# A change to a kernel

A Trainium2 kernel in raw Bass. Each change is traced through the code before it is run; then its result is given, and at the end why.

## The inputs

From the reference program:

~~~python
D_MODEL = 1024
BATCH = 1
SEQ = 1024
DEPTH = 1
HEAD_DIM = 64
N_ATTN_HEADS = 8
N_KV_HEADS = 2
GQA_GROUP = N_ATTN_HEADS // N_KV_HEADS
ATTN_WIDTH = N_ATTN_HEADS * HEAD_DIM
KV_WIDTH = N_KV_HEADS * HEAD_DIM
N_RWKV_HEADS = 8
RWKV_WIDTH = N_RWKV_HEADS * HEAD_DIM
MIX_WIDTH = ATTN_WIDTH + RWKV_WIDTH
WINDOW = 128
BLOCK = 128
DECAY_LORA = 64
ICLR_LORA = 64
GATE_LORA = 128
RWKV_SHIFT_WIDTH = 3 * RWKV_WIDTH + DECAY_LORA + ICLR_LORA + GATE_LORA
IN_WIDTH = ATTN_WIDTH + 2 * KV_WIDTH + RWKV_SHIFT_WIDTH
D_FF = 4 * D_MODEL
RMS_EPS = 1e-6
GN_EPS = 64e-5
L2_EPS = 1e-12
NEG_INF = -1e30
kernel_name = 'hybrid_swa_sink_alibi_rwkv7_block'
_drawn_inputs = setup_inputs
def setup_inputs(seed: int = 0) -> dict:
    key = jax.random.key(seed)
    ks = jax.random.split(key, 20)
    f32 = jnp.float32
    L = DEPTH
    def nrm(k, shape, scale):
        return jax.random.normal(k, shape, f32) * scale
    return {
        'x': nrm(ks[0], (BATCH, SEQ, D_MODEL), 1.0),
        'attn_norm_g': 1.0 + nrm(ks[1], (L, D_MODEL), 0.02),
        'w_in': nrm(ks[2], (L, D_MODEL, IN_WIDTH), D_MODEL ** -0.5),
        'attn_sinks': nrm(ks[3], (L, N_ATTN_HEADS), 1.0),
        'rwkv_mu': jax.random.uniform(ks[4], (L, RWKV_SHIFT_WIDTH), f32),
        'w0': jax.random.uniform(ks[5], (L, RWKV_WIDTH), f32, -4.0, 0.0),
        'w2': nrm(ks[6], (L, DECAY_LORA, RWKV_WIDTH), 0.5 * DECAY_LORA ** -0.5),
        'a0': nrm(ks[7], (L, RWKV_WIDTH), 0.1),
        'a2': nrm(ks[8], (L, ICLR_LORA, RWKV_WIDTH), ICLR_LORA ** -0.5),
        'g2': nrm(ks[9], (L, GATE_LORA, RWKV_WIDTH), GATE_LORA ** -0.5),
        'k_k': 0.85 + nrm(ks[10], (L, RWKV_WIDTH), 0.02),
        'k_a': 1.0 + nrm(ks[11], (L, RWKV_WIDTH), 0.02),
        'r_k': nrm(ks[12], (L, RWKV_WIDTH), 0.1),
        'ln_x_w': 1.0 + nrm(ks[13], (L, RWKV_WIDTH), 0.02),
        'ln_x_b': nrm(ks[14], (L, RWKV_WIDTH), 0.02),
        'w_out': nrm(ks[15], (L, MIX_WIDTH, D_MODEL), MIX_WIDTH ** -0.5),
        'mlp_norm_g': 1.0 + nrm(ks[16], (L, D_MODEL), 0.02),
        'w_up': nrm(ks[17], (L, D_MODEL, D_FF), D_MODEL ** -0.5),
        'w_down': nrm(ks[18], (L, D_FF, D_MODEL), D_FF ** -0.5),
        'final_norm_g': 1.0 + nrm(ks[19], (D_MODEL,), 0.02),
    }
def setup_inputs(seed=0):
    import zlib
    import numpy as np
    out = dict(_drawn_inputs(seed))
    spreads = {}
    factors = {'attn_norm_g': 3.44,
     'w2': 3.881,
     'a0': 3.799,
     'k_k': 200.0,
     'k_a': 6.749,
     'ln_x_w': 196.383,
     'ln_x_b': 200.0,
     'mlp_norm_g': 15.977,
     'final_norm_g': 23.154,
     'attn_sinks': 64.0}
    for name, (base, spread) in spreads.items():
        noise = np.random.default_rng([zlib.crc32(name.encode()), seed]).standard_normal(out[name].shape)
        drawn = base * np.exp(spread * noise) if base else spread * noise
        out[name] = __import__('jax').numpy.asarray(drawn.astype(out[name].dtype))
    for name, factor in factors.items():
        out[name] = (out[name] * factor).astype(out[name].dtype)
    return out
~~~

## The kernel

This version passes the check below. Parts that the changes do not touch are left out, as marked.

~~~python
from contextlib import ExitStack
import math
import concourse.bass as bass
from concourse import mybir
F32 = mybir.dt.float32
F32R = mybir.dt.float32r
ALU = mybir.AluOpType
ACT = mybir.ActivationFunctionType
AX = mybir.AxisListType
P = 128
SEQ = 1024
D = 1024
KT = D // P
EARLY = 3
LOW_POOL, LOW_V = (0, 4, 6), (1, 2, 3, 5, 7)
HEAD = 64
HEADS = 8
KV = 2
PAIRS = HEADS // 2
CHUNK = 64
TILES = SEQ // P
CHUNKS = P // CHUNK
HALF = 512
D_FF = 4 * D
R0, RK0, RV0, RWA, RG = 0, 4, 8, 12, 13
Q0, K0, V0 = 14, 18, 19
N_IN = 20
N_SHIFT = Q0
N_OUT = 8
GROUPS = 4
UNITS = N_IN + N_OUT + GROUPS * 16
RMS_EPS = 1e-6
GN_EPS = 64e-5
L2_EPS = 1e-12
LOG_DECAY = math.exp(-0.5)
SCALE = HEAD ** -0.5
FAR = 1.0e32
LEVELS = CHUNK.bit_length() - 1
# ... lines 39 to 59 stand in the diff
    for _step, _lag in SCHEDULE:
        if 0 <= _i + _lag < TILES:
            ORDER.append((_step, _i + _lag))
        if _i == TILES - 1 and _step in AFTER:
            ORDER.append(("res", AFTER[_step]))
ORDER += LAST
MAKES = {
# ... lines 67 to 79 stand in the diff
    MAKES[f"tx{_k}"] = [(f"tx{_g}_{_k}", 4 + _g) for _g in range(2)]
    MAKES[f"z{_k}"] = [(f"z{_g}_{_k}", 2 + _g) for _g in range(2)]
del MAKES["tx1"]
BANK = {name: b for makes in MAKES.values() for name, b in makes}
BANK_USES = {b: [(name, t) for step, t in ORDER for name, to in MAKES.get(step, ()) if to == b] for b in range(8)}
USE = {use: i for uses in BANK_USES.values() for i, use in enumerate(uses)}
READER = {
    "lora_w": ("xw0", 1, 1), "lora_a": ("aa0", 1, 1), "ss": ("ssm", 1, 1), "rnT": ("rnT", 1, 1), "rx": ("kk", 1, 1),
    "bonus": ("bonus", 1, 1), "res_a": ("res", 2, 1), "res_b": ("res", 2, 2),
    "tr_a": ("A_tok", 1, 1), "tr_b": ("B_tok", 1, 1), "tr_k": ("K_tok", 1, 1), "tr_v": ("V_tok", 1, 1),
    "vt": ("va_tok", 1, 1), "o": ("o", 1, 1), "oT": ("oT", 1, 1), "lv": ("LV", 1, 1), "wg0": ("WG0", 1, 1),
    "wg1": ("WG1", 1, 1), "rq": ("QT", 1, 1), "yy": ("yc", 1, 1), "gate": ("yn5", 1, 1), "outT": ("rw", 1, 1),
}
for _i, _n in enumerate(("00", "10", "01", "11")):
    READER["sc" + _n] = ("sc", 8, 2 * _i + 2)
    READER["pt" + _n] = ("pT", 4, _i + 1)
for _g in range(2):
    READER[f"lab{_g}"] = ("LT", 2, _g + 1)
    READER[f"lak{_g}"] = ("LakT", 2, _g + 1)
    READER[f"mrb{_g}"] = ("MrbT", 2, _g + 1)
    READER[f"mrk{_g}"] = ("MrkR", 2, _g + 1)
    READER[f"xt{_g}"] = ("X", 2 * (LEVELS - 1), _g + 1)
    READER[f"c{_g}"] = ("phi", 4, 2 * _g + 2)
    READER[f"st{_g}"] = ("state", 2, _g + 1)
    for _k in range(1, LEVELS):
        READER[f"y{_g}_{_k}"] = ("IY", 2 * (LEVELS - 1), 2 * (_k - 1) + _g + 1)
        READER[f"z{_g}_{_k}"] = ("X", 2 * (LEVELS - 1), 2 * _k + _g + 1)
        READER[f"tx{_g}_{_k}"] = ("XT", 2 * (LEVELS - 1), 2 * (_k - 2) + _g + 1)
    READER[f"z{_g}_{LEVELS - 1}"] = ("XT", 2 * (LEVELS - 1), 2 * (LEVELS - 2) + _g + 1)
def build(nc, x, w_all, vec, sinks, w2a2, g2, ln_w, ln_b, fin_g, out):
    with ExitStack() as ctx:
        def sb(name, shape, dt=F32):
            return ctx.enter_context(nc.sbuf_tensor(name, shape, dt))
        vecs = sb("vecs", [P, N_VEC])
        ident = sb("ident", [P, P])
        ones = sb("ones", [P, P])
        w_raw = [sb(f"w_raw{i}", [P, KT, P]) for i in range(2)]
        neg_half = sb("neg_half", [P, 8])
        BASE = -(-nc.sbuf_base // 64) * 64
        TOP = nc.sbuf_usable_end // 64 * 64
        KB4 = 4 * SEQ
        class Region:
            def __init__(self, base, end=TOP):
                self.at, self.end = base, end
            def __call__(self, name, shape, dt=F32):
                t = nc.alloc_sbuf_tensor_at(name, shape, dt, offset=self.at)
                self.at += -(-4 * math.prod(shape[1:]) // 32) * 32
                assert self.at <= self.end, (name, self.at, self.end)
                return t
# ... lines 129 to 139 left out
        incl = r("incl", [P, P])
# ... lines 141 to 144 left out
        ident64 = r("ident64", [P, HEAD])
# ... lines 146 to 164 left out
        toks = [P, HEADS, HEAD]
# ... lines 166 to 174 left out
        sc = [r(f"sc{i}", [P, 2, 2 * P]) for i in range(4)]
        X = [r(f"X{i}", block) for i in range(2)]
        XT = [r(f"XT{i}", block) for i in range(2)]
        rq = r("rq", block)
        va_tok = [r(f"va_tok{i}", [P, P]) for i in range(2)]
        assert r.at >= BASE + (29 + 2 * EARLY) * KB4
        A_LV = r("A_LV", [P, 3, HEADS, HEAD])
        A_tok, LV = [A_LV[:, i] for i in range(2)], A_LV[:, 2]
        QT = A_LV[:, 2].rearrange("p h d -> p (h d)").rearrange("p (a t) -> p a t", t=P)
        V_tok = [r(f"V_tok{i}", toks) for i in range(2)]
        gs = [r(f"gs{i}", [P, P]) for i in range(2)]
        MrbT = [r(f"MrbT{i}", block) for i in range(2)]
        MrkT = [r(f"MrkT{i}", block) for i in range(2)]
        WG = r("WG", [P, HEADS, 2, HEAD])
# ... lines 189 to 191 left out
        state = [r(f"state{i}", block) for i in range(2)]
        yc, y_sq, bv = r("yc", block), r("y_sq", block), r("bv", toks)
# ... lines 194 to 199 left out
        diag = X[0][:].rearrange("p a b -> p (a b)").rearrange("p (h d) -> p h d", d=HEAD)
# ... lines 201 to 238 left out
        NAMES = """tw gs gg xw0 aa0 xw1 aa1 xw2 aa2 cs dm dp dpe pm pe e1 e2 pc kx ksq ssm rn rnT kk t2 k2 at kka bt kt
            rt rk ah bh kh A_tok B_tok K_tok V_tok bonus va_tok sc mx m nm dsink es p den rden pT o oT
            LT LI0 LI1 MrbT LakT MrkR MrkT XT1_0 XT1_1 XT X IY LV WG0 WG1 rq QT diag phi psi state
            mu yc ysq var rs rstd yn1 yn2 yn3 bv bvb yn5 rw zero res""".split()
# ... lines 243 to 255 left out
        def bank(name):
            return ps[BANK[name]]
# ... lines 258 to 260 left out
        def wait_bank(pe, name, t):
            i = USE[name, t]
            if i:
                wait_read(pe, *BANK_USES[BANK[name]][i - 1])
        def wait_full(eng, name, t):
            eng.wait_ge(bank_full[BANK[name]], USE[name, t] + 1)
        def filled(name):
            return bank_full[BANK[name]]
        def tile(t):
            return slice(t * P, (t + 1) * P)
        def slot(g, i):
            return 2 * (2 * (g // 2) + i) + g % 2
        def halves(ap, g):
            return ap[HEAD * g:HEAD * (g + 1)]
# ... lines 275 to 290 left out
        def _(sp):
# ... lines 292 to 314 left out
            sp.wait_ge(done["gs"], TILES)
# ... lines 316 to 328 left out
        def _(act):
            def A(o, i, f=ACT.Copy, **kw):
                return nc.scalar.activation(o, i, f, **kw)
            def need(name, n):
                if n > 0:
                    act.wait_ge(done[name], n)
# ... lines 335 to 373 left out
            def lora(t):
# ... lines 375 to 378 left out
            def gs_(t):
                if t > 1:
                    wait_full(act, "gate", t - 2)
                A(gs[t % 2][:], zT[:, RG, tile(t)], ACT.Tanh, scale=0.5).then_inc(done["gs"], 1)
            def sig(t):
# ... lines 384 to 387 left out
            def norm_T(t):
                wait_full(act, "rnT", t)
                A(rn_T, bank("rnT")[0:HEADS, 0:P]).then_inc(done["rnT"], 1)
            def exps(t):
# ... lines 392 to 408 left out
            def tr_kv(t):
                b = t % 2
                if t > 1:
                    need("bv", t - 1)
# ... lines 413 to 420 left out
                A(va_tok[b][:], bank("vt")[:, 0:P]).then_inc(done["va_tok"], 1)
            def probs(t):
# ... lines 423 to 427 left out
                for g in range(4):
                    for i in range(2):
                        c = slot(g, i)
                        A(sc[g][:, i, lo:], sc[g][:, i, lo:], ACT.Exp, bias=nm[:, c:c + 1], scale=SCALE,
                          accum_out=sums[:, c:c + 1]).then_inc(done["p"], 1)
            def probs_T(t):
                first, by = (1, 2) if t == 0 else (0, 1)
                for g, name in enumerate(("pt00", "pt10", "pt01", "pt11")):
                    wait_full(act, name, t)
                    A(view(sc[g][:].rearrange("p a b -> p (a b)"), 4)[:, first::by, :],
                      view(bank(name)[:], 4)[:, first::by, :]).then_inc(done["pT"], 1)
            def o_T(t):
                wait_full(act, "oT", t)
                A(zT[:, Q0:Q0 + PAIRS, tile(t)], view(bank("oT")[:], PAIRS)).then_inc(done["oT"], 1)
            def mrk(t):
                wait_full(act, "mrk0", t)
                if t:
                    wait_full(act, "yy", t - 1)
                for g in range(2):
                    wait_full(act, f"mrk{g}", t)
                    A(MrkT[g][:], view(bank(f"mrk{g}")[:], PAIRS)).then_inc(done["MrkR"], 1)
            def xt(t):
                need("phi", 4 * t)
                for g in range(2):
                    wait_full(act, f"xt{g}", t)
                    A(X[g][:], view(bank(f"xt{g}")[:], PAIRS)).then_inc(done["X"], 1)
            def lv(t):
                wait_full(act, "lv", t)
                A(LV, view(bank("lv")[:], HEADS)).then_inc(done["LV"], 1)
# ... lines 457 to 469 left out
            def wg(t):
# ... lines 471 to 473 left out
            def c_(t):
                need("state", 2 * t)
                for c in range(CHUNKS):
                    wait_full(act, f"c{c}", t)
                    for g in range(2):
                        src = halves(view(bank(f"c{c}")[:], PAIRS), g)[:, :, HEAD:]
                        A(halves(psi[c], g)[:, :, HEAD * g:HEAD * (g + 1)], src).then_inc(done["psi"], 1)
            def bv_(t):
                need("yc", t + 1)
                need("var", t)
                A(y_sq[:], yc[:], ACT.Square).then_inc(done["ysq"], 1)
            def out_T(t):
                wait_full(act, "outT", t)
                A(zT[:, R0:R0 + PAIRS, tile(t)], view(bank("outT")[:], PAIRS)).then_inc(done["rw"], 1)
            def split_mixed(k):
                A(u_hi[:, k, :], mixed(k)).then_inc(o_hi_ok, 1)
            def split_a(_):
                wait_full(act, "st0", TILES - 1)
                need("phi", 4 * TILES)
                need("oT", TILES)
# ... lines 494 to 496 left out
            def out_b(_):
                need("rw", TILES)
                need("state", 2 * TILES)
# ... lines 500 to 503 left out
            run({"proj": proj, "shifted": shifted, "mix": mix, "split_a": split_a, "out_b": out_b,
                 "tanh": tanh, "lora": lora, "gs": gs_, "sig": sig, "rnT": norm_T, "exps": exps, "dpe": dpe,
                 "tr_ab": tr_ab, "tr_kv": tr_kv, "p": probs, "pt": probs_T, "oT": o_T, "mrk": mrk, "xt": xt,
                 "lv": lv, "wg": wg, "c": c_, "bv": bv_, "outT": out_T}
# ... lines 508 to 561 left out
        def _(pool):
# ... lines 563 to 587 left out
            def chunk_masks():
                for mask, first in ((strict, -1), (incl, 0)):
# ... lines 590 to 602 left out
            def other_constants():
# ... lines 604 to 611 left out
                select(view(head_up[:], HEADS), [[-1, HEADS], [0, HEAD]], 0, 1, 0.0, ALU.is_equal)
                step(G.tensor_tensor(ident64[:], ident[:, 0:HEAD], ident[:, HEAD:P], ALU.add))
# ... lines 614 to 638 left out
            def need(name, n):
                if n > 0:
                    pool.wait_ge(done[name], n)
# ... lines 642 to 648 left out
            def mix(_):
                pool.wait_ge(dve_read, 2 * N_IN)
                for i in range(2):
                    for tns in (phi[i], psi[i], state[i]):
# ... lines 653 to 659 left out
            def li(t):
# ... lines 661 to 664 left out
                need("QT", t)
                TT(per_chunk(rq[:]), per_chunk(rt[:]), spread(pm[t % 2][:], CHUNK)).then_inc(done["rq"], 1)
            def cum(t):
# ... lines 668 to 671 left out
            def gs_(t):
                need("gs", t + 1)
                G.tensor_scalar(gs[t % 2][:], gs[t % 2][:], 0.5, 0.5, ALU.mult, ALU.add).then_inc(done["gg"], 1)
            def exps(t):
# ... lines 676 to 700 left out
            def mrk_m(t):
                for g in range(2):
                    need("MrkR", 2 * t + g + 1)
                    TT(MrkT[g][:], MrkT[g][:], across(incl[:], PAIRS)).then_inc(done["MrkT"], 1)
            def z5(t):
                wait_full(pool, f"tx0_{LEVELS - 1}", t)
                need("pc", t + 1)
                TT(diag, across(ident64[:], 2 * PAIRS), spread(pc[t % 2][:], HEAD)).then_inc(done["diag"], 1)
            def bv_(t):
# ... lines 710 to 712 left out
                TT(bv[:], V_tok[t % 2][:], spread(bonus[t % 2][:], HEAD)).then_inc(done["bv"], 1)
                need("bv", t + 1)
                TT(bv[:], bv[:], view(lnb_s[:], HEADS), ALU.add).then_inc(done["bvb"], 1)
            def var(t):
# ... lines 717 to 721 left out
            def split_a(_):
# ... lines 723 to 729 left out
            run({"proj": proj, "shifted": shifted, "mix": mix, "split_a": split_a, "out_b": out_b, "tanh": tanh, "li": li, "cum": cum, "gs": gs_, "exps": exps, "dpe": dpe, "abk": abk, "hats": hats,
                 "mrk_m": mrk_m, f"z{LEVELS - 1}": z5, "bv": bv_, "var": var})
# ... lines 732 to 754 left out
        def _(dve):
            V = nc.vector
            def need(name, n):
                if n > 0:
                    dve.wait_ge(done[name], n)
# ... lines 760 to 818 left out
            def lora(t):
# ... lines 820 to 824 left out
            def ssq(t):
                wait_full(dve, "ss", t)
                if t:
                    wait_full(dve, "rnT", t - 1)
                V.tensor_scalar(rn8[:], bank("ss")[:, 0:HEADS], L2_EPS ** 2, None, ALU.max).then_inc(done["ssm"], 1)
            def cum(t):
# ... lines 831 to 837 left out
            def mid(t):
# ... lines 839 to 844 left out
            def rx(t):
                need("kx", t + 1)
                wait_full(dve, "rx", t)
                TT(kk[:], kk[:], view(bank("rx")[:], PAIRS)).then_inc(done["kk"], 1)
# ... lines 849 to 873 left out
            def scores(groups):
                def biased(t):
                    lo = P if t == 0 else 0
                    if t:
                        wait_full(dve, "oT", t - 1)
                    need("rden", t)
                    for g, name in groups:
                        wait_full(dve, name, t)
                        for i in range(2):
                            head = 2 * (g // 2) + i + PAIRS * (g % 2)
                            slope = 2.0 ** -(head + 1)
                            V.scalar_tensor_tensor(out=sc[g][:, i, lo:], in0=dist[:, lo:], scalar=-slope / SCALE,
                                                   in1=bank(name)[:, 2 * P * i + lo:2 * P * (i + 1)],
                                                   op0=ALU.mult, op1=ALU.add).then_inc(done["sc"], 1)
                        need("sc", 8 * t + 2 * g + 2)
                        V.tensor_reduce(mx[:, slot(g, 0):slot(g, 1) + 1:2], sc[g][:, :, lo:], AX.X, ALU.max)\
# ... lines 890 to 907 left out
            def o_(t):
                wait_full(dve, "o", t)
                need("rden", t + 1)
                TT(view(sc[0][:].rearrange("p a b -> p (a b)"), HEADS), view(bank("o")[:], HEADS), spread(den[:], HEAD))\
                    .then_inc(done["o"], 1)
            def masked(name, dst, mask, key):
                def evacuate(t):
                    if t and name == "mrb":
                        wait_full(dve, "yy", t - 1)
                    for g in range(2):
                        n = f"{name}{g}"
                        wait_full(dve, n, t)
                        TT(dst[g][:], view(bank(n)[:], PAIRS), across(mask[:], PAIRS)).then_inc(done[key], 1)
                return evacuate
            def li(t):
# ... lines 923 to 933 left out
            def wg(t):
# ... lines 935 to 937 left out
            def rq_(t):
                wait_full(dve, "rq", t)
                need("rq", t + 1)
                TT(QT[:], view(bank("rq")[:], PAIRS), rq[:], ALU.add).then_inc(done["QT"], 1)
            def c_(t):
                need("diag", t + 1)
                dg = diag.rearrange("p (a c) d -> p a c d", c=CHUNKS)
                for c in range(CHUNKS):
                    need("psi", 4 * t + 2 * c + 2)
                    for g in range(2):
                        TT(halves(phi[c], g)[:, :, HEAD * g:HEAD * (g + 1)],
                           halves(view(bank(f"c{c}")[:], PAIRS), g)[:, :, 0:HEAD], halves(dg, g)[:, :, c, :],
                           ALU.add).then_inc(done["phi"], 1)
            def advance(c):
                def new_state(t):
                    wait_full(dve, f"st{c}", t)
                    need("psi", 4 * t + 2 * c + 2)
                    if c:
                        wait_full(dve, "yy", t)
                    elif t:
                        wait_full(dve, "st1", t - 1)
                    TT(state[1 - c][:], view(bank(f"st{c}")[:], PAIRS), psi[c][:], ALU.add).then_inc(done["state"], 1)
                return new_state
            yh = view(yc[:].rearrange("p a b -> p (a b)"), HEADS)
            def mu_(t):
                wait_full(dve, "yy", t)
                V.tensor_reduce(mu8[:], view(bank("yy")[:], HEADS), AX.X, ALU.add).then_inc(done["mu"], 1)
                need("mu", t + 1)
                if t:
                    wait_full(dve, "outT", t - 1)
                V.scalar_tensor_tensor(out=yh, in0=spread(mu8[:], HEAD), scalar=-1.0 / HEAD,
                                       in1=view(bank("yy")[:], HEADS), op0=ALU.mult, op1=ALU.add).then_inc(done["yc"], 1)
            def var_(t):
                need("ysq", t + 1)
                V.tensor_reduce(var8[:], view(y_sq[:].rearrange("p a b -> p (a b)"), HEADS), AX.X, ALU.add)\
                    .then_inc(done["var"], 1)
                need("var", t + 1)
                V.tensor_scalar(var8[:], var8[:], 1.0 / HEAD, GN_EPS, ALU.mult, ALU.add).then_inc(done["rs"], 1)
            def yn(t):
                need("rstd", t + 1)
                TT(yh, yh, spread(rstd8[:], HEAD)).then_inc(done["yn1"], 1)
                need("yn1", t + 1)
                TT(yc[:], yc[:], view(lnw_s[:], PAIRS)).then_inc(done["yn2"], 1)
            def gate_(t):
                need("yn2", t + 1)
                need("bvb", t + 1)
                TT(yh, yh, bv[:], ALU.add).then_inc(done["yn3"], 1)
                need("yn3", t + 1)
                wait_full(dve, "gate", t)
                TT(yc[:], yc[:], view(bank("gate")[:], PAIRS)).then_inc(done["yn5"], 1)
            def residual(i):
                need("V_tok", TILES)
                for j, name in enumerate(("res_a", "res_b")):
                    wait_full(dve, name, i)
                    V.tensor_copy(x2[:, 4 * j:4 * j + 4, tile(i)], view(bank(name)[:], 4)).then_inc(done["res"], 1)
            def low_part(k):
                dve.wait_ge(o_hi_ok, k + 1)
                TT(u_lo[:, k, :], mixed(k), u_hi[:, k, :].bitcast(F32), ALU.subtract).then_inc(o_lo_v, 1)
            def split_a(_):
                for k in LOW_V:
                    if k < EARLY:
                        low_part(k)
            def out_b(_):
                for k in LOW_V:
                    if k >= EARLY:
                        low_part(k)
            run({"proj": proj, "mix": mix, "split_a": split_a, "out_b": out_b, "yg": gate_,
# ... lines 1005 to 1011 stand in the diff
            need("res", 2 * TILES)
            for j in range(N_OUT):
                for h in range(2):
                    n = N_IN + j
                    dve.wait_ge(proj_full, 2 * n + h + 1)
                    o = x2[:, j, h * HALF:(h + 1) * HALF]
                    V.tensor_tensor(o, o, ps[2 * (n % 2) + h][:], ALU.add).then_inc(dve_read, 1)
                dve.wait_ge(x2_sq, j + 1)
                if j:
                    dve.wait_ge(x2_acc, j)
                    V.tensor_tensor(acc3[:], acc3[:], sq3[j % 2][:], ALU.add).then_inc(x2_acc, 1)
                else:
                    V.tensor_copy(acc3[:], sq3[0][:]).then_inc(x2_acc, 1)
            dve.wait_ge(ss3_full, 1)
            V.tensor_copy(rs8[:], ps[4][:, 0:TILES]).then_inc(ss3_full, 1)
            dve.wait_ge(ss3_full, 2)
            factors(2, rs8, view(sq3[1][:], TILES))
            copy_factors(2, rs3b)
            dve.wait_ge(rs_ok, 4)
            with dve.Fori(0, GROUPS) as g:
                with dve.Fori(0, 4) as i:
                    for p in range(2):
                        e = 8 * g + 2 * i + p
                        dve.wait_ge(act_read, 2 * e + 2)
                        V.tensor_tensor(u_r[p][:], u_r[p][:], rs3b[:], ALU.mult).then_inc(u_scaled, 1)
                with dve.Fori(0, 4) as i:
                    for p in range(2):
                        n = U_UP + 16 * g + 8 + 2 * i + p
                        for h in range(2):
                            dve.wait_ge(proj_full, 2 * n + h + 1)
                            o = x2[:, bass.ds(2 * i + p, 1), h * HALF:(h + 1) * HALF]
                            V.tensor_tensor(o, o, ps[2 * p + h][:].unsqueeze(1), ALU.add)\
                                .then_inc(dve_read, 1)
            dve.wait_ge(fin_in, 16)
            for i in range(TILES):
                c = slice(i, i + 1)
                dve.wait_ge(fin_sq, 2 * i + 2)
                V.tensor_tensor(rs5[:, c], ss5[:, 2 * i:2 * i + 1], ss5[:, 2 * i + 1:2 * i + 2], ALU.add).then_inc(fin_rs, 1)
                dve.wait_ge(fin_rs, 2 * i + 1)
                V.tensor_scalar(rs5[:, c], rs5[:, c], 1.0 / D, RMS_EPS, ALU.mult, ALU.add).then_inc(fin_rs, 1)
                dve.wait_ge(fin_root, i + 1)
                for j in range(2):
                    f = 2 * TILES + 2 * i + j
                    V.scalar_tensor_tensor(out=o_s[i][:, j * HALF:(j + 1) * HALF], in0=ps[4 + f % 4][:],
                                           scalar=rs5[:, c], in1=fg_s[:, j * HALF:(j + 1) * HALF],
                                           op0=ALU.mult, op1=ALU.mult).then_inc(fin_y, 1)
        @block_.tensor
        def _(pe):
            M = nc.tensor.matmul
            def need(name, n):
                if n > 0:
                    pe.wait_ge(done[name], n)
# ... lines 1064 to 1071 left out
            def unit(m, p, hi, lo, ready=lambda k: None, apart=False, blocks=range(KT)):
# ... lines 1073 to 1075 left out
                for part in ((0,), (1,)) if apart else ((0, 1),):
                    for k in blocks:
                        ready((k, part[0]) if apart else k)
                        for s, (w, a) in enumerate(((w_hi, hi), (w_hi, lo), (w_lo, hi))):
                            for h in part:
                                o = M(ps[2 * p + h][:], w[p][:, k, :], a[:, k, h * HALF:(h + 1) * HALF],
# ... lines 1082 to 1093 left out
            def spread_factors(n, diagonal):
                pe.wait_ge(rs_diag, n)
                for h in range(2):
                    M(ps[4 + h][:], ones[:], diagonal[:, h * HALF:(h + 1) * HALF], start=True, stop=True)\
# ... lines 1098 to 1116 left out
            def four(name, t, f):
# ... lines 1118 to 1120 left out
                o.then_inc(filled(name), 1)
            def heads(name, t, f):
                wait_bank(pe, name, t)
                for h in range(HEADS):
                    o = f(bank(name)[:, h * HEAD:(h + 1) * HEAD], h, *divmod(h, 2))
                o.then_inc(filled(name), 1)
            def product(to, w, m):
                return M(to, w, m, start=True, stop=True)
            def turned(to, src):
                return nc.tensor.transpose(to, src, ident[:])
            def lora(t):
                need("tw", t + 1)
                four("lora_w", t, lambda to, a: product(to, w2a2_s[0:64, a * P:(a + 1) * P], tw[0:64, :]))
                four("lora_a", t, lambda to, a: product(to, w2a2_s[64:P, a * P:(a + 1) * P], zT[64:P, RWA, tile(t)]))
            def ssq(t):
                need("ksq", t + 1)
                wait_bank(pe, "ss", t)
                for a in range(PAIRS):
                    o = product(bank("ss")[:, 2 * a:2 * a + 2], k2[:, a, :], pair_sel[:])
                o.then_inc(filled("ss"), 1)
            def norm_T(t):
                need("rn", t + 1)
                wait_bank(pe, "rnT", t)
                turned(bank("rnT")[0:HEADS, 0:P], rn8[:]).then_inc(filled("rnT"), 1)
            def rx(t):
                need("rnT", t + 1)
                four("rx", t, lambda to, a: product(to, head_up[0:HEADS, a * P:(a + 1) * P], rn_T))
            def tr_ab(t):
                need("ah", t + 1)
                four("tr_a", t, lambda to, a: turned(to, cs[:, a, :]))
                need("bh", t + 1)
                four("tr_b", t, lambda to, a: turned(to, dm[:, a, :]))
            def tr_kv(t):
                need("kh", t + 1)
                four("tr_k", t, lambda to, a: turned(to, e2[:, a, :]))
                four("tr_v", t, lambda to, a: turned(to, zT[:, RV0 + a, tile(t)]))
                need("rk", t + 1)
                wait_bank(pe, "bonus", t)
                for a in range(PAIRS):
                    o = product(bank("bonus")[:, 2 * a:2 * a + 2], e1[:, a, :], rk_w[:, a, :])
                o.then_inc(filled("bonus"), 1)
                wait_bank(pe, "vt", t)
                turned(bank("vt")[:, 0:P], zT[:, V0, tile(t)]).then_inc(filled("vt"), 1)
            def attend(groups):
                def queries_keys(t):
                    lo = P if t == 0 else 0
                    for g, name in groups:
                        wait_bank(pe, name, t)
                        par = g % 2
                        for i in range(2):
                            o = product(bank(name)[:, 2 * P * i + lo:2 * P * (i + 1)],
                                        halves(zT, par)[:, Q0 + 2 * (g // 2) + i, tile(t)],
                                        halves(zT, par)[:, K0, t * P - P + lo:t * P + P])
                        o.then_inc(filled(name), 1)
                return queries_keys
            def probs_T(t):
                for g, name in enumerate(("pt00", "pt10", "pt01", "pt11")):
                    need("p", 8 * t + 2 * g + 2)
                    wait_bank(pe, name, t)
                    for i in range(2):
                        for k in range(1 if t == 0 else 0, 2):
# ... lines 1182 to 1200 stand in the diff
                four("oT", t, lambda to, a: turned(to, o_tok[:, a, :]))
            def scores(name, keys, queries, *ready):
                def keys_queries(t):
                    for r in ready:
                        need(r, t + 1)
                    for g in range(2):
                        wait_bank(pe, f"{name}{g}", t)
                    for a in range(PAIRS):
                        for g in range(2):
                            o = product(bank(f"{name}{g}")[:, a * P:(a + 1) * P], halves(keys, g)[:, a, :],
                                        halves(queries, g)[:, a, :])
                            if a == PAIRS - 1:
                                o.then_inc(filled(f"{name}{g}"), 1)
                return keys_queries
            def xt(t):
                for g in range(2):
                    need(f"XT1_{g}", t + 1)
                    four(f"xt{g}", t, lambda to, a: turned(to, XT[g][:, a, :]))
            def lv(t):
                need("LakT", 2 * t + 2)
                need("V_tok", t + 1)
                heads("lv", t, lambda to, h, a, g: product(to, LakT[g][:, a, :], V_tok[t % 2][:, h, :]))
            turns = 2 * (LEVELS - 1)
            def y(k):
                def level_y(t):
                    for g in range(2):
                        if k == 1:
                            need(f"LI{g}", t + 1)
                        need("X", turns * t + 2 * (k - 1) + g + 1)
                        four(f"y{g}_{k}", t, lambda to, a: product(to, LT[g][:, a, :], X[g][:, a, :]))
                return level_y
            def tx(k):
                def turn_x(t):
                    for g in range(2):
                        four(f"tx{g}_{k}", t, lambda to, a: turned(to, X[g][:, a, :]))
                return turn_x
            def z(k):
                def level_z(t):
                    for g in range(2):
                        need("IY", turns * t + 2 * (k - 1) + g + 1)
                        if k > 1:
                            need("XT", turns * t + 2 * (k - 2) + g + 1)
                        if k < LEVELS - 1:
                            four(f"z{g}_{k}", t, lambda to, a: product(to, XT[g][:, a, :], IY[g][:, a, :]))
                        else:
                            four(f"z{g}_{k}", t, lambda to, a: product(to, IY[g][:, a, :], XT[g][:, a, :]))
                return level_z
            def wg(t):
                need("XT", turns * (t + 1))
                need("A_tok", t + 1)
                need("LV", t + 1)
                b = t % 2
                for i in range(2):
                    four(f"wg{i}", t, lambda to, j: product(
                        to, XT[j % 2][:, (PAIRS * i + j) // 2, :], A_LV[:, b::2 - b, PAIRS * i + j, :]))
            def rq_(t):
                need("WG0", t + 1)
                need("MrbT", 2 * t + 2)
                wait_bank(pe, "rq", t)
                for h in range(HEADS):
                    if h == PAIRS:
                        need("WG1", t + 1)
                    a, g = divmod(h, 2)
                    o = product(halves(bank("rq"), g)[:, a * P:(a + 1) * P], W_s[:, h, :], MrbT[g][:, a, :])
                o.then_inc(filled("rq"), 1)
            def c_(t):
                b = t % 2
                need("B_tok", t + 1)
                need("K_tok", t + 1)
                for c in range(CHUNKS):
                    wait_bank(pe, f"c{c}", t)
                    for h in range(HEADS):
                        a, g = divmod(h, 2)
                        to = halves(bank(f"c{c}"), g)[:, a * P:(a + 1) * P]
                        row = slice(c * CHUNK, (c + 1) * CHUNK)
                        product(to[:, 0:HEAD], W_s[row, h, :], B_tok[b][row, h, :])
                        M(to[:, HEAD:], B_tok[b][row, h, :], G_s[row, h, :], start=True, stop=False)
                        o = M(to[:, HEAD:], K_tok[b][row, h, :], V_tok[b][row, h, :], start=False, stop=True)
                    o.then_inc(filled(f"c{c}"), 1)
            def advance(c):
                def next_state(t):
                    need("phi", 4 * t + 2 * c + 2)
# ... lines 1283 to 1295 stand in the diff
                          skip_group_check=True)
                    for g in range(2):
                        h = 2 * a + g
# ... lines 1299 to 1305 stand in the diff
                product(bank("gate")[:], gs[t % 2][:], g2_s[:]).then_inc(filled("gate"), 1)
            def out_T(t):
                need("yn5", t + 1)
                four("outT", t, lambda to, a: turned(to, yc[:, a, :]))
            def residual(i):
                pe.wait_ge(x_in[i % 2], 16 * (TILES // 2 + i // 2 + 1))
                for j, name in enumerate(("res_a", "res_b")):
                    four(name, i, lambda to, a: turned(to, xs3[i % 2][:, (4 * j + a) * P:(4 * j + a + 1) * P]))
            def mixed_ready(k):
                if k in LOW_V:
                    pe.wait_ge(o_lo_v, LOW_V.index(k) + 1)
                else:
                    pe.wait_ge(o_lo_ok, LOW_POOL.index(k) + 1)
            def out_a(_):
                for b in range(2):
                    wait_read(pe, *BANK_USES[b][-1])
                unit(N_IN // 2, 0, u_hi, u_lo, mixed_ready, blocks=range(EARLY))
            def out_b(_):
                unit(N_IN // 2, 0, u_hi, u_lo, mixed_ready, blocks=range(EARLY, KT))
# ... lines 1325 to 1335 stand in the diff
                wait_read(pe, *uses[-1])
            unit(N_IN // 2, 1, u_hi, u_lo)
            with pe.Fori(1, N_OUT // 2) as i:
                for p in range(2):
                    pe.wait_ge(dve_read, 2 * N_IN + 4 * i + 2 * p - 2)
                    unit(N_IN // 2 + i, p, u_hi, u_lo)
            def block_ready(k):
                pe.wait_ge(n_lo_ok, k + 1)
            def up(g, first=False):
                for p in range(2):
                    pe.wait_ge(dve_read, 2 * (N_IN + N_OUT + 8 * g) - 2 * (1 - p))
                    if first:
                        unit(U_UP // 2, p, n_hi, n_lo, block_ready)
                        if p == 0:
                            pe.wait_ge(x2_acc, N_OUT)
                            for i in range(TILES):
                                o = M(ps[4][:, i:i + 1], acc3[:, tile(i)], ones[:, 0:1], start=True, stop=True)
                            o.then_inc(ss3_full, 1)
                        else:
                            spread_factors(2, sq3[1])
                    else:
                        unit(U_UP // 2 + 8 * g, p, n_hi, n_lo)
                with pe.Fori(1, 4) as i:
                    for p in range(2):
                        pe.wait_ge(act_read, 2 * (8 * g + 2 * i + p - 1))
                        unit(U_UP // 2 + 8 * g + i, p, n_hi, n_lo)
            def down(g):
                def inside_ready(k):
                    if k == 0 or k == KT - 1:
                        pe.wait_ge(u_lo_ok, 8 * g + (KT if k else KT - 1))
                with pe.Fori(0, 4) as i:
                    for p in range(2):
                        pe.wait_ge(act_read, 2 * (8 * g + 8) - 2 * (1 - p))
                        pe.wait_ge(dve_read, 2 * (N_IN + N_OUT + 8 * g + 2 * i + p - 1))
                        unit(U_UP // 2 + 8 * g + 4 + i, p, u_hi, u_lo, inside_ready)
            up(0, first=True)
            down(0)
            with pe.Fori(1, GROUPS) as g:
                up(g)
                down(g)
            pe.wait_ge(dve_read, 2 * (N_IN + N_OUT + 8 * GROUPS))
            for i in range(TILES):
                turn(fin_y, lambda k: x2[:, k, tile(i)], i)
def kernel(x, attn_norm_g, w_in, attn_sinks, rwkv_mu, w0, w2, a0, a2, g2, k_k, k_a, r_k,
           ln_x_w, ln_x_b, w_out, mlp_norm_g, w_up, w_down, final_norm_g):
    import numpy as np
    import concourse.bacc as bacc
    from concourse.bass_utils import run_bass_kernel_spmd as run
    def arr(a):
# ... lines 1385 to 1391 left out
    q = wi[:, :512].reshape(D, 2, 4, HEAD).transpose(0, 2, 1, 3).reshape(D, 512)
    wo = np.asarray(w_out)[0]
    o = wo[:512].reshape(2, 4, HEAD, D).transpose(1, 0, 2, 3).reshape(512, D)
# ... lines 1395 to 1415 left out
~~~

## The check

Each version is built for the chip and then run in the instruction-level simulator with its race detector on. The run must end, and the outputs must be finite and agree with the reference within bounds. A version can fail by a data race, a semaphore race, a deadlock, NaN or inf, wrong values, a read of memory that it has not written, or a refusal by the build. The simulator fills memory that was never written with NaN and refuses most reads of bytes that still belong to an earlier tile.

## Change 1, to the kernel above

~~~diff
--- before.py
+++ after.py
@@ -39,21 +39,21 @@
 C_MU, C_W0, C_A0, C_KK, C_KA, C_RK = 0, 14, 18, 22, 26, 30
 C_G1, C_G2, N_VEC = 34, 42, 50
 SCHEDULE = [
-    ("lab", 0), ("li", 0), ("lora", 1), ("lak", 0), ("yy", -1), ("st1", -1), ("mu", -1),
-    ("mrb", 0), ("sig", 1), ("ssq", 1), ("mrk", 0), ("bv", -1), ("xt", 0), ("pt", 0), ("lv", 0),
-    ("y1", 0), ("o", 0), ("var", -1), ("cum", 1), ("z1", 0),
-    ("y2", 0), ("tx2", 0), ("rnT", 1), ("oT", 0), ("mid", 1), ("mrk_m", 0), ("yn", -1), ("z2", 0),
-    ("y3", 0), ("tx3", 0), ("rx", 1), ("gate", -1), ("yg", -1), ("exps", 1), ("gs", 1), ("z3", 0),
+    ("lab", 0), ("yy0", -1), ("li", 0), ("lora", 1), ("yy1", -1), ("lak", 0), ("yy2", -1), ("mrb", 0), ("yy3", -1),
+    ("st1", -1), ("mu", -1), ("mrb_m", 0), ("sig", 1), ("ssq", 1), ("mrk", 0), ("bv", -1), ("xt", 0), ("pt", 0), ("lv", 0),
+    ("y1", 0), ("o_a", 0), ("var", -1), ("cum", 1), ("z1", 0), ("o_b", 0),
+    ("y2", 0), ("tx2", 0), ("rnT", 1), ("o", 0), ("mid", 1), ("mrk_m", 0), ("yn", -1), ("z2", 0),
+    ("y3", 0), ("tx3", 0), ("oT", 0), ("rx", 1), ("gate", -1), ("yg", -1), ("exps", 1), ("gs", 1), ("z3", 0),
     ("y4", 0), ("tx4", 0), ("outT", -1), ("dpe", 1), ("sc_a", 1), ("abk", 1), ("z4", 0),
     ("y5", 0), ("tx5", 0), ("sc_b", 1), ("hats", 1), ("z5", 0),
     ("wg", 0), ("tr_ab", 1), ("tanh", 2), ("rq", 0), ("c", 0), ("tr_kv", 1), ("st0", 0), ("p", 1), ("den", 1),
 ]
-AFTER = {"y2": 0, "z2": 1, "y3": 2, "z3": 3, "y4": 4, "z4": 5, "y5": 6, "wg": 7}
+AFTER = {"mrk_m": 0, "z2": 1, "y3": 2, "z3": 3, "y4": 4, "z4": 5, "y5": 6, "wg": 7}
 FIRST = [("proj", Q0), ("shifted", 0), ("tanh", 0), ("lora", 0), ("sig", 0), ("proj", Q0 + 1), ("ssq", 0), ("cum", 0), ("proj", Q0 + 2),
          ("rnT", 0), ("mid", 0), ("exps", 0), ("proj", Q0 + 3), ("rx", 0), ("dpe", 0), ("proj", K0), ("proj", V0),
          ("mix", 0), ("abk", 0), ("tanh", 1), ("sc_a", 0), ("hats", 0), ("gs", 0), ("sc_b", 0), ("tr_ab", 0),
          ("tr_kv", 0), ("p", 0), ("den", 0)]
-LAST = [("split_a", 0), ("yy", TILES - 1), ("st1", TILES - 1), ("mu", TILES - 1), ("bv", TILES - 1), ("gate", TILES - 1),
+LAST = [("split_a", 0)] + [(f"yy{_a}", TILES - 1) for _a in range(PAIRS)] + [ ("st1", TILES - 1), ("mu", TILES - 1), ("bv", TILES - 1), ("gate", TILES - 1),
         ("var", TILES - 1), ("yn", TILES - 1), ("yg", TILES - 1), ("out_a", 0), ("outT", TILES - 1), ("out_b", 0)]
 ORDER = list(FIRST)
 for _i in range(TILES):
@@ -67,13 +67,13 @@
     "lora": [("lora_w", 6), ("lora_a", 7)], "ssq": [("ss", 6)], "rnT": [("rnT", 6)], "rx": [("rx", 6)],
     "tr_ab": [("tr_a", 6), ("tr_b", 7)], "tr_kv": [("tr_k", 6), ("tr_v", 7), ("bonus", 6), ("vt", 7)],
     "sc_a": [("sc00", 6), ("sc10", 7)], "sc_b": [("sc01", 6), ("sc11", 7)],
-    "pt": [("pt00", 6), ("pt10", 7), ("pt01", 6), ("pt11", 7)], "o": [("o", 6)], "oT": [("oT", 7)],
+    "pt": [("pt00", 6), ("pt10", 7), ("pt01", 6), ("pt11", 7)], "o_a": [("o", 6)], "oT": [("oT", 7)],
     "lab": [("lab0", 0), ("lab1", 1)], "lak": [("lak0", 4), ("lak1", 5)],
     "mrb": [("mrb0", 0), ("mrb1", 1)], "mrk": [("mrk0", 4), ("mrk1", 5)],
     "xt": [("xt0", 0), ("xt1", 1)], "lv": [("lv", 4)],
     "wg": [("wg0", 2), ("wg1", 3)], "rq": [("rq", 0)], "c": [("c0", 4), ("c1", 5)],
     "res": [("res_a", 6), ("res_b", 7)],
-    "st0": [("st0", 2)], "st1": [("st1", 2)], "yy": [("yy", 3)], "gate": [("gate", 7)], "outT": [("outT", 7)],
+    "st0": [("st0", 2)], "st1": [("st1", 2)], "yy0": [("yy", 3)], "gate": [("gate", 7)], "outT": [("outT", 7)],
 }
 for _k in range(1, LEVELS):
     MAKES[f"y{_k}"] = [(f"y{_g}_{_k}", _g) for _g in range(2)]
@@ -1005,7 +1005,7 @@
                  "lora": lora, "ssq": ssq, "cum": cum, "mid": mid, "rx": rx, "res": residual, "abk": abk, "hats": hats,
                  "sc_a": scores([(0, "sc00"), (1, "sc10")]), "sc_b": sc_max, "den": den_, "o": o_,
                  "lab": masked("lab", LT, strict, "LT"), "lak": masked("lak", LakT, strict, "LakT"),
-                 "mrb": masked("mrb", MrbT, incl, "MrbT"), "li": li, "wg": wg, "rq": rq_, "c": c_,
+                 "mrb_m": masked("mrb", MrbT, incl, "MrbT"), "li": li, "wg": wg, "rq": rq_, "c": c_,
                  "st0": advance(0),
                  "st1": advance(1), "mu": mu_, "var": var_, "yn": yn}
                 | {f"y{k}": y(k) for k in range(1, LEVELS)})
@@ -1182,19 +1182,23 @@
                             q = 2 * i + k
                             o = turned(bank(name)[:, q * P:(q + 1) * P], sc[g][:, i, k * P:(k + 1) * P])
                     o.then_inc(filled(name), 1)
-            def o_(t):
-                wait_bank(pe, "o", t)
-                need("va_tok", t + 1)
-                for g in range(4):
-                    need("pT", 4 * t + g + 1)
-                    for i in range(2):
-                        c = slot(g, i)
-                        kv = g % 2
-                        for k in range(1 if t == 0 else 0, 2):
-                            o = M(bank("o")[:, c * HEAD:(c + 1) * HEAD], sc[g][:, i, k * P:(k + 1) * P],
-                                  va_tok[(t - 1 + k) % 2][:, kv * HEAD:(kv + 1) * HEAD],
-                                  start=k == 0 or t == 0, stop=k == 1)
-                o.then_inc(filled("o"), 1)
+            def weighted(groups):
+                def heads_of(t):
+                    if 0 in groups:
+                        wait_bank(pe, "o", t)
+                        need("va_tok", t + 1)
+                    for g in groups:
+                        need("pT", 4 * t + g + 1)
+                        for i in range(2):
+                            c = slot(g, i)
+                            kv = g % 2
+                            for k in range(1 if t == 0 else 0, 2):
+                                o = M(bank("o")[:, c * HEAD:(c + 1) * HEAD], sc[g][:, i, k * P:(k + 1) * P],
+                                      va_tok[(t - 1 + k) % 2][:, kv * HEAD:(kv + 1) * HEAD],
+                                      start=k == 0 or t == 0, stop=k == 1)
+                    if 3 in groups:
+                        o.then_inc(filled("o"), 1)
+                return heads_of
             def o_T(t):
                 need("o", t + 1)
                 o_tok = view(sc[0][:].rearrange("p a b -> p (a b)"), PAIRS)
@@ -1283,13 +1287,14 @@
                     need("state", 2 * t + c)
                     four(f"st{c}", t, lambda to, a: product(to, phi[c][:, a, :], state[c][:, a, :]))
                 return next_state
-            def yy(t):
-                b = t % 2
-                need("QT", t + 1)
-                need("MrkT", 2 * t + 2)
-                need("state", 2 * t + 1)
-                wait_bank(pe, "yy", t)
-                for a in range(PAIRS):
+            def yy(a):
+                def outputs(t):
+                    b = t % 2
+                    if a == 0:
+                        need("QT", t + 1)
+                        need("MrkT", 2 * t + 2)
+                        need("state", 2 * t + 1)
+                        wait_bank(pe, "yy", t)
                     for c in range(CHUNKS):
                         row = slice(c * CHUNK, (c + 1) * CHUNK)
                         M(bank("yy")[row, a * P:(a + 1) * P], QT[:, a, row], state[c][:, a, :], start=True, stop=False,
@@ -1299,7 +1304,9 @@
                         to = bank("yy")[:, h * HEAD:(h + 1) * HEAD]
                         M(to, MrbT[g][:, a, :], G_s[:, h, :], start=False, stop=False, skip_group_check=True)
                         o = M(to, MrkT[g][:, a, :], V_tok[b][:, h, :], start=False, stop=g == 1, skip_group_check=True)
-                o.then_inc(filled("yy"), 1)
+                    if a == PAIRS - 1:
+                        o.then_inc(filled("yy"), 1)
+                return outputs
             def gate_(t):
                 need("gg", t + 1)
                 wait_bank(pe, "gate", t)
@@ -1325,11 +1332,12 @@
             run({"proj": proj, "shifted": shifted, "mix": mix, "out_a": out_a, "out_b": out_b,
                  "lora": lora, "ssq": ssq, "res": residual, "rnT": norm_T, "rx": rx, "tr_ab": tr_ab, "tr_kv": tr_kv,
                  "sc_a": attend([(0, "sc00"), (1, "sc10")]), "sc_b": attend([(2, "sc01"), (3, "sc11")]),
-                 "pt": probs_T, "o": o_, "oT": o_T,
+                 "pt": probs_T, "o_a": weighted((0, 1)), "o_b": weighted((2, 3)), "oT": o_T,
                  "lab": scores("lab", bt, at, "bt", "at"), "lak": scores("lak", kt, at, "kt"),
                  "mrb": scores("mrb", bt, rt, "rt"), "mrk": scores("mrk", kt, rt),
                  "xt": xt, "lv": lv, "wg": wg, "rq": rq_, "c": c_, "st0": advance(0), "st1": advance(1),
-                 "yy": yy, "gate": gate_, "outT": out_T}
+                 "gate": gate_, "outT": out_T}
+                | {f"yy{a}": yy(a) for a in range(PAIRS)}
                 | {f"y{k}": y(k) for k in range(1, LEVELS)} | {f"z{k}": z(k) for k in range(1, LEVELS)}
                 | {f"tx{k}": tx(k) for k in range(2, LEVELS)})
             for uses in BANK_USES.values():
~~~

### Trace

1. Hunks in diff order, without judgement.
- `SCHEDULE`: PE step `yy` becomes `yy0`..`yy3`, mixed with `li`, `lora`, `lak`, `mrb`. DVE gets `mrb_m` after `mu`. PE's `o` becomes `o_a` and `o_b`. DVE's `o` moves behind `rnT`, and `oT` behind `tx3`.
- `AFTER`: `res` 0 moves from `y2` to `mrk_m`. `LAST`: `yy` becomes four steps.
- `MAKES`: bank 6 `o` is keyed on `o_a`, bank 3 `yy` on `yy0`.
- DVE dict: `mrb_m` evacuates banks 0 and 1 into `MrbT`.
- PE `weighted(groups)` fills bank 6; PE `yy(a)` fills bank 3; the PE dict takes the new names.

2. Names. Could a step be lost or run on the wrong engine? PE has `mrb`, `o_a`, `o_b`, `yy0`..`yy3`, `oT`. DVE has `mrb_m` and `o`. The printed entries of the ACT and Pool dicts use none of the renamed keys. `run` itself is left out; the passing schedule already holds steps that only some engines list. `LAST` expands to four `yy` entries at tile 7. Every name has an owner.

3. Bank 3, t=3 finishing in iteration 4. `yy0` runs `wait_bank(pe, "yy", t)`; the preceding use is `wg1` of tile 3, read under `WG1`. Between `yy0` and `yy3` PE fills 6,7 (`lora`), 4,5 (`lak`) and 0,1 (`mrb`), so bank 3 is untouched. The next use is `z1_1`, which waits for `yc`. One increment comes after a=3: `if a == PAIRS - 1`. `USE` has one entry per tile, so counts match.

4. Does splitting break accumulation in bank 3? For each a, two `start=True` matmuls cover rows 0-63 and 64-127, then `MrbT` and `MrkT` products add on columns a*128..a*128+127. The Trainium skill's PSUM page says a first matmul clears written-bits of the whole bank in its quadrants, not the data. Pair a is complete before a+1 starts, as in the old loop, and matmuls between steps go to other banks. Closed.

5. Operands of the late parts of `yy`. `need("QT")`, `need("MrkT")` and `need("state")` sit only at a=0, and PE issues the rest later on the same queue. Could an operand be overwritten meanwhile?
- `MrbT`: PE `mrb(4)` only fills banks 0,1. DVE writes `MrbT` in `mrb_m` after `if t and name == "mrb": wait_full(dve, "yy", t - 1)`, and that semaphore rises after `yy3`.
- `MrkT`: ACT `mrk` has `wait_full(act, "yy", t - 1)`.
- `QT` shares `A_LV[:, 2]` with `LV`. ACT's `lv` waits for bank `lv`, which PE fills after `yy3`; that page says matmuls complete in program order.
- `state[0]`: `advance(1)` waits for `yy`. `state[1]`: `advance(0)` of the next tile waits for `st1` of t-1, issued after `yy3`.
- `G_s` and `V_tok`: their next writes belong to `wg(4)` and `tr_kv(5)`, whose PE fills follow `yy3`.

6. Does `mrb` before `yy3` close a cycle? PE `mrb(4)` needs `rt` 5 from the previous iteration and a read of `lab0`/`lab1` (`LT`). DVE's `lab` precedes everything waiting on `yy`, and `masked` waits for `yy` only under the name `mrb`. `lak` needs banks 4,5 freed by `c0`,`c1`, read by DVE in iteration 3. DVE order is `lab, li, lora, lak, st1, mu, mrb_m`, as before. The body of DVE `li` is left out; even a wait there on `yy(3)` would not be something `lab` or `yy` depends on. Bank 0's next use, `xt0`, waits for `MrbT` 2t+1; `mrb_m` precedes DVE's `y1`. No cycle.

7. Bank 6 at t=3. Uses: `ss`(4), `pt00`, `pt01`, `o`, `rnT`(4), `rx`(4). `o_a` waits `pT` 4t+3 from `pt01`. `weighted((0,1))` needs `pT` 13 and 14; `weighted((2,3))` needs 15 and 16 and increments. Between them PE runs `z1` in banks 2,3, and nobody touches bank 6. Each head's columns finish k=0,1 together, so clears do not lose a sum. At t=0 only k=1 runs, with `start` true. DVE's `o` waits for full, which comes after `o_b`. Its write to `sc[0]` therefore follows PE's reads of all four `sc`.

8. Is `rnT` before DVE's `o` a deadlock? PE `rnT(4)` waits in `wait_bank` for done["o"] 4. DVE gets there through `y1`, `var`, `cum`, `y2`, whose PE fills precede `rnT`. ACT's `rnT` stalls until PE fills it, and the `z1` and `tx2` PE fills are earlier in the order. `mid` comes after `o`. What PE waits for does not wait for `rnT(4)` through any printed line. `ssq(4)` waits only for `rnT` of tile 3.

9. `oT`, bank 7: uses are `pt11`(3), `oT`(3), `gate`(2). PE `oT` needs `o` 4 and the read of `pt11`, `pT` 16. `gate` waits for ACT's `oT`, placed before it. `sc_a(4)` on DVE still has `wait_full(dve, "oT", t - 1)` before rewriting `sc`, and it stays behind `oT`. ACT's `tr_kv(4)` overwrites `va_tok[0]`, which `o(3)` reads as its previous block; ACT has waited for bank `oT` of tile 3 by then, and PE filled that after `o_b`. Closed.

10. Last tile, i=7. Order: `o_a, var, z1, o_b, y2, tx2, o, mrk_m, res 0, yn, z2, res 1, y3, res 2, tx3, oT, gate, yg, z3, res 3`. Had `res` 0 stayed after `y2`, PE would wait for done["o"] 8 while DVE sat in `residual(0)` before `o`. The new `AFTER` places it after `o`, so `res_a` waits for a read already earlier on DVE. `res_b` 0 waits for `pt11`, read by ACT. `oT(7)` waits for `res_b` 2, read by DVE in `res` 2, ahead of it. `res_b` 3 waits for `gate(6)`, read by DVE in `yg`, also ahead.

11. Could `x2` writes of `res` 1 and 2 damage something `oT(7)` still reads? The placement of `x2` is left out. The old order already put `res` 0 before `oT`, writing slices of all eight blocks, but that covers only tile 0's columns. `need("V_tok", TILES)` guards the residual. No printed line shows an overlap with `sc[0]`.

12. `LAST`: `yy0`..`yy3` at tile 7, then `st1`, `mu`. `split_a` on ACT waits for `st0` full, `phi` 32 and `oT` 8, all filled earlier. `out_a` waits for the final uses of banks 0 and 1, unchanged. `gate(7)` on bank 7 waits for the latest `res_b`, drained by DVE inside iteration 7.

13. Weighing. No fault appears. The riskiest new access is `mrb` in the middle of `yy`, closed by the `yy` wait in `masked`, now in `mrb_m`. The riskiest order is `rnT` ahead of DVE's `o`, closed by DVE reaching `o` without needing `rnT`. Leftover risk lies in unprinted waits and aliases around the later `oT`. The forecast is a pass.

Verdict before the run: it passes the check (chance of passing: 87 in 100).

### Result

The version passed the check.

## Why change 1 passed

A near version deadlocked:

~~~text
DeadlockException: Deadlock detected!
simulate(): machine quiescent with 51 timeline(s) still parked — deadlock:
  core 0 I-1335: parked on SemWait { wait: SyncWait { sync_type: semaphore, id: 130, ant_name: Some("bank_full4"), wait_mode: sem_ge_imm, wait_value: Some(60), wait_reg: None }, receive_overhead_ns: 8 }
  core 0 I-236: parked on SemWait { wait: SyncWait { sync_type: semaphore, id: 133, ant_name: Some("bank_full7"), wait_mode: sem_ge_imm, wait_value: Some(84), wait_reg: None }, receive_overhead_ns: 0 }
[cut]
~~~

From that version to this one:

~~~diff
--- before.py
+++ after.py
@@ -49,5 +49,5 @@
     ("wg", 0), ("tr_ab", 1), ("tanh", 2), ("rq", 0), ("c", 0), ("tr_kv", 1), ("st0", 0), ("p", 1), ("den", 1),
 ]
-AFTER = {"y2": 0, "z2": 1, "y3": 2, "z3": 3, "y4": 4, "z4": 5, "y5": 6, "wg": 7}
+AFTER = {"mrk_m": 0, "z2": 1, "y3": 2, "z3": 3, "y4": 4, "z4": 5, "y5": 6, "wg": 7}
 FIRST = [("proj", Q0), ("shifted", 0), ("tanh", 0), ("lora", 0), ("sig", 0), ("proj", Q0 + 1), ("ssq", 0), ("cum", 0), ("proj", Q0 + 2),
          ("rnT", 0), ("mid", 0), ("exps", 0), ("proj", Q0 + 3), ("rx", 0), ("dpe", 0), ("proj", K0), ("proj", V0),
~~~

The easiest break is the last tile. The change moves DVE's `("o", 0)` behind `tx2`, while `res` steps enter ORDER only in iteration 7. By the code, `res_a` uses bank 6 straight after `o`, so PE's `wait_bank` in `residual(0)` needs `done["o"]` at 8. `"mrk_m": 0` keeps this right: `("mrk_m", 0)` stands after `("o", 0)`, so in-order DVE runs `o(7)` first.

The near version has `"y2": 0`. There PE waits in `res` 0 for `done["o"]` 8, while DVE sits in `residual(0)` on `wait_full(dve, name, i)` for `res_a`, ahead of its own `o`. The cycle closes.

The message fits. Bank 4 has eight uses per tile, so 56 before tile 7; then `lak0`, `mrk0`, `lv` and `tx0_2` make 57 to 60. The parked `bank_full4` >= 60 is `tx0_2` of tile 7, the PE step right behind `res` 0. Bank 7 has 83 uses before `res` 0, so 84 is `res_b` 0. The printed part does not name the bank 6 pair.

The split `yy` is safe because `masked` under `mrb` and ACT's `mrk` wait for `yy` of the earlier tile, and its one increment follows a=3.

The trace in hindsight. The forecast was right. Step 10 decided it: it named the very cycle that `res` 0 after `y2` would form and the `AFTER` entry that prevents it. Its order and waits recount correctly.

Step 8 is false where it says "`ssq(4)` waits only for `rnT` of tile 3". DVE's `ssq` also has `wait_full(dve, "ss", t)`, and PE's `ssq` has `need("ksq", t + 1)`. Neither depends on `rnT(4)` in any printed line, so the conclusion stands.

Steps 2, 6, 8, 11 and 12 touched left-out lines (`run`, DVE `li`, `cum`, the place of `x2`, `split_a`). The pass settles those doubts for the simulator only; a chip run is not run.

To carry over. When a reader step is moved later in a shared static step order, check every step inserted only in the last iteration that reuses the same PSUM bank: the old reader must precede the new use's reader on its in-order engine.
